# A change to a kernel

A Trainium2 kernel in raw Bass. Each change is traced through the code before it is run; then its result is given, and at the end why.

## The inputs

From the reference program:

~~~python
D_MODEL = 1024
BATCH = 1
SEQ = 256
DEPTH = 2
HEAD_DIM = 64
Q_BLOCK = 128
GLA_HEADS = 4
GLA_DK = 64
GLA_DV = 128
GLA_GATE_RANK = 16
GLA_GATE_TAU = 16.0
GLA_CHUNK = 64
DSA_HEADS = 8
IDX_HEADS = 8
IDX_DIM = 64
DSA_TOPK_MAX = 256
FOX_HEADS = 8
FORGET_BIAS_MEAN = 2.0
DIL_HEADS = 8
DIL_PATTERNS = ((128, 1), (512, 4), (2048, 16))
REL_BUCKETS = 32
REL_MAX_DIST = 2048
REL_HEADS = 8
D_FF = 2816
N_EXPERTS = 8
TOP_K = 2
D_FF_EXPERT = 3584
ALPHA = (2 * DEPTH) ** 0.25
BETA = (8 * DEPTH) ** -0.25
LN_EPS = 1e-5
AB_SPLITS = (GLA_HEADS * GLA_DK, GLA_HEADS * GLA_DK, GLA_HEADS * GLA_DV, GLA_HEADS * GLA_DV, GLA_GATE_RANK,
             DSA_HEADS * HEAD_DIM, DSA_HEADS * HEAD_DIM, DSA_HEADS * HEAD_DIM,
             IDX_HEADS * IDX_DIM, IDX_DIM, IDX_HEADS)
CD_SPLITS = (FOX_HEADS * HEAD_DIM, FOX_HEADS * HEAD_DIM, FOX_HEADS * HEAD_DIM, FOX_HEADS,
             DIL_HEADS * HEAD_DIM, DIL_HEADS * HEAD_DIM, DIL_HEADS * HEAD_DIM)
W_AB = sum(AB_SPLITS)
def setup_inputs(seed=0):
    out = dict(first_inputs(seed))
    for name, value in second_inputs(seed + 1).items():
        if name != "x":
            out[name + "_2"] = value
    return out
def setup_inputs(seed=0):
    import zlib
    import numpy as np
    out = dict(_drawn_inputs(seed))
    spreads = {}
    factors = {'b_gate_a': 4.054,
     'g_norm_a': 8.0,
     'b_forget': 33.664,
     'mix_norm_g_2': 5.167,
     'conv_b_2': 9.813,
     'conv_ln_g_2': 18.81,
     'conv_ln_b_2': 19.562,
     'ffn_norm_g_2': 3.972,
     'final_norm_g_2': 7.738}
    for name, (base, spread) in spreads.items():
        noise = np.random.default_rng([zlib.crc32(name.encode()), seed]).standard_normal(out[name].shape)
        drawn = base * np.exp(spread * noise) if base else spread * noise
        out[name] = jnp.asarray(drawn.astype(out[name].dtype))
    for name, factor in factors.items():
        out[name] = (out[name] * factor).astype(out[name].dtype)
    return out
~~~

## The kernel

This version passes the check below. Parts that the changes do not touch are left out, as marked.

~~~python
import concourse.bass as bass
from concourse import mybir
from contextlib import ExitStack
F32 = mybir.dt.float32
F32R = mybir.dt.float32r
I32 = mybir.dt.int32
U32 = mybir.dt.uint32
ALU = mybir.AluOpType
ACT = mybir.ActivationFunctionType
AX = mybir.AxisListType
P = 128
T = 256
TT = T // P
D = 1024
KT = D // P
H = 8
HD = 64
TOPK = 64
F_DENSE = 2816
F_MOE = 3584
FC = 256
NE = 8
UNITS = 6
UW = 2048
ALPHA = 4.0 ** 0.25
NEG = -1e30
TAKEN = -3e38
REL = 384
CONV = 31
LN_EPS = 1e-5
# ... lines 31 to 36 stand in the diff
FM = 512
NCH_M = F_MOE // FM
L_BODY = 6 * NCH_M
AHEAD = 3
LENGTHS = [18 + 3 * NCH_D + 16, 11 + 3 * NCH_D]
def up_unit(c):
    return 4 * c if c < 2 else 6 * c - 4
def turn_unit(c):
    return up_unit(c + 1) if c < NCH_M - 1 else L_BODY - 5
SILU_AT = [up_unit(c) + 1 + AHEAD for c in range(NCH_M)]
GATE_AT = [up_unit(c) + 3 + AHEAD for c in range(NCH_M)]
COPY_AT = [turn_unit(c) + AHEAD + (c < NCH_M - 1) for c in range(NCH_M)]
TURNED_AT = 13
DISPATCH_AT = 20
GATHERED_AT = up_unit(NCH_M - 1) + 4 + AHEAD
ROWS_AT = 27
HOMES_AT = 16
CD_SCORES = [0, 1, 2, 3, 4, 5, 6, 7, 10, 11, 12, 13, 16, 17, 18, 19]
# ... lines 55 to 89 left out
def build(nc, x_in, ln_g, ln_b, rel_table, w_in_ab, w_gate_a, b_gate_a, g_norm_a, w_out_ab, w_in_cd,
# ... lines 91 to 93 left out
          c_ident, c_cum, c_causal, c_iota, c_onehot, c_rowsel, c_token, out):
    ctx = ExitStack()
    with ctx:
        def sb(name, shape, dt=F32):
            return ctx.enter_context(nc.sbuf_tensor(name, shape, dt))
        def sem(name):
            return ctx.enter_context(nc.semaphore(name))
# ... lines 101 to 122 left out
        third_low_at = nc.sbuf_base
        tq = sb("tq", [P, 4, T])
        nr = sb("nr", [P, TT, 512])
        wl3 = nc.alloc_sbuf_tensor_at("wl3", [P, UW], F32R, offset=third_low_at)
        tk = sb("tk", [P, 4, T])
        nv = sb("nv", [P, TT, 512])
        ta = sb("ta", [P, 4, T])
        tb = sb("tb", [P, 4, T])
        nw = sb("nw", [P, TT, 512])
        wgate = nw[0:16, 0, 0:256]
        bgate = nw[0:1, 1, 0:256]
        nt = tb[0:24, 0, :]
        kiT = sb("kiT", [P, T])
        wi = sb("wi", [P, TT, 8])
        score_at = nc.sbuf_base
        score = sb("score", [P, TT, T])
        keymask = nc.alloc_sbuf_tensor_at("keymask", [P, TT, T], F32R, offset=score_at)
        lg = sb("lg", [P, 2, 512])
        third_at = nc.sbuf_base
        pr = sb("pr", [P, 2, 512])
        pT = sb("pT", [P, 2, 512])
        wh3 = nc.alloc_sbuf_tensor_at("wh3", [P, UW], F32R, offset=third_at)
# ... lines 145 to 151 stand in the diff
        trip_i = sb("trip_i", [1, 1], I32)
        half = sb("half", [P, 8])
        table = sb("table", [P, 2 * NE + 1, 6])
        cur = sb("cur", [P, 6])
        slotg = sb("slotg", [P, 1])
        spin = sb("spin", [P, P], F32R)
        psum = ctx.enter_context(nc.psum_tensor("psum", [P, 8, 512], F32))
        bank = [psum[:, i, :] for i in range(8)]
        rel_rows = nc.dram_tensor("rel_rows", (3, H, REL), F32, kind="Internal").ap()
        rel_dram = nc.dram_tensor("rel_scratch", (3, P, H, REL), F32, kind="Internal").ap()
        x_rows = nc.dram_tensor("x_rows", (T, D), F32, kind="Internal").ap()
        sum_rows = nc.dram_tensor("sum_rows", (T + P, D), F32, kind="Internal").ap()
        uf = u.rearrange("p t d -> p (t d)")
        onehot = uf[0:33, 0:3 * REL].rearrange("p (a n) -> p a n", a=3)
        relrow = gA.rearrange("p h n -> p (h n)")[0:8, 0:3 * REL].rearrange("p (a n) -> p a n", a=3)
        gz = pr[:, 0, :].rearrange("p (t n) -> p t n", t=2)
        ga_ = pr[:, 1, :].rearrange("p (t n) -> p t n", t=2)
        yf = y.rearrange("p t d -> p (t d)")
        gq, gk, gqo = (yf[:, 512 * i:512 * i + 512].rearrange("p (c t) -> p c t", c=2) for i in range(3))
        gko = pr.rearrange("p i n -> p (i n)")[:, 0:768].rearrange("p (c t) -> p c t", c=2)
        wnraw = yf[:, 0:KT * NARROW]
        def early(w):
            return w[:, 0:KT * 152].rearrange("p (k n) -> p k n", k=KT)
        def later(w):
            return w[:, KT * 152:KT * NARROW].rearrange("p (k n) -> p k n", k=KT)
# ... lines 177 to 183 stand in the diff
        mixg = lg.rearrange("p a n -> p (a n)")
        hs = tk[:, 0:2, :]
        hn = tk[:, 2:4, :]
        mTh, mTl = (w[:, 0:8 * P].rearrange("p (c f t) -> p c f t", c=2, f=4) for w in (wnh, wnl))
        mh = tk.rearrange("p c t -> p (c t)")[:, 0:FM]
        mg = tk.rearrange("p c t -> p (c t)")[:, FM:2 * FM]
        upper_half = [wh[:, 0, :], wh[:, 1, :], wh3[:, :]]
        lower_half = [wl[:, 0, :], wl[:, 1, :], wl3[:, :]]
        disp = nv[:, 0, 0:T].rearrange("p (t j) -> p t j", t=TT)
        dispT = nv[:, 1, 0:T]
        token_of = topi[:, 0:1]
        home = topi[:, 8:9]
        ye = y[:, 0, :]
        spare_row = small[:, 74:75]
        from_spare = small[:, 188:190]
        xe = ta.rearrange("p c t -> p (c t)")
        negmax = small[:, 0:8]
        rsum = small[:, 8:40]
# ... lines 202 to 224 left out
        nfT = gnat[0:8, 0, :]
# ... lines 226 to 234 left out
        ident_in = sem("ident_in")
        x_in_sem = [sem("x_in_0"), sem("x_in_1")]
        small_in = sem("small_in")
        ln_in = sem("norm_weights")
        late_in = sem("late_constants")
        rel_out = sem("rel_rows_out")
        rel_spread = [sem(f"rel_rows_spread_{i}") for i in range(3)]
        rel_in = [sem(f"rel_bias_in_{i}") for i in range(3)]
        rel_ready = sem("rel_row_ready")
        tr_done = sem("transposed")
        tr_evac = sem("transposed_upper")
        tr_low = sem("transposed_lower")
        step_done = sem("step_done")
        step_evac = sem("step_copied")
        idx_scores = sem("indexer_scores")
        idx_relu = sem("indexer_relu")
        idx_acc = sem("indexer_summed")
# ... lines 252 to 257 stand in the diff
        gla_A = sem("gla_products")
        gla_Am = sem("gla_products_masked")
        gla_o = sem("gla_out")
        gla_sq = sem("gla_squares")
        gla_done = sem("gla_normed")
        a_scores = sem("scores_ready")
        a_max = sem("max_ready")
        a_exp = sem("probs_ready")
        a_tr = sem("probs_transposed")
        a_pT = sem("probs_copied")
        a_pv = sem("probs_used")
        a_done = sem("heads_normed")
        o_turned = sem("mixer_out_transposed")
        o_high = sem("mixer_out_upper")
        o_low = sem("mixer_out_lower")
        sums_done = sem("sums_ready")
        sums_evac = sem("sums_copied")
        sums_ready = sem("norm_row_sums_ready")
# ... lines 276 to 448 left out
        def _(pe):
            halves = Split()
            steps = [0]
# ... lines 452 to 467 left out
            def keep_busy(n, b):
                for _ in range(n):
                    pe.matmul(bank[b].rearrange("p (a j) -> p a j", a=4), spin[:, :], spin[:, :].unsqueeze(1).broadcast_to([P, 4, P]),
                              start=True, stop=True)
# ... lines 472 to 477 left out
            def step_bank():
                j = steps[0]
                steps[0] += 1
                if j >= 2:
                    pe.wait_ge(step_evac, j - 1)
                return bank[6 + j % 2]
            def proj_transposed(middle=None):
                ps = step_bank()
                h_, l_ = split_unit("cols")
                for c in range(2):
# ... lines 488 to 490 left out
                    for k in range(KT):
                        need(k)
                        last = thirds(ps[:, c * T:(c + 1) * T], (h_[:, k, n], l_[:, k, n]), (xTh[:, k, :], xTl[:, k, :]),
# ... lines 494 to 496 left out
            def proj_natural(middle=None):
                ps = step_bank()
                h_, l_ = split_unit("cols")
                for t in range(TT):
# ... lines 501 to 503 left out
                    for k in range(KT):
                        last = thirds(ps[:, t * 256:(t + 1) * 256], (h_[:, k, :], l_[:, k, :]), (xTh[:, k, m], xTl[:, k, m]),
# ... lines 506 to 508 left out
            def narrow(part, c0, n):
                ps = step_bank()
                for k in range(KT):
                    need(k)
                    last = thirds(ps[0:n, 0:T], (part(wnh)[:, k, c0:c0 + n], part(wnl)[:, k, c0:c0 + n]), (xTh[:, k, :], xTl[:, k, :]),
                                  k == 0, k == KT - 1)
                last.then_inc(step_done, 1)
                pe.wait_ge(step_evac, steps[0])
                ps = step_bank()
                for t in range(TT):
                    last = pe.transpose(ps[:, t * n:(t + 1) * n], nt[0:n, t * P:(t + 1) * P], ident[0:n, 0:n])
                last.then_inc(step_done, 1)
            def transposes(src, n=None, ks=range(KT), spins=(0, 0, 0)):
                for t in range(TT):
                    keep_busy(spins[t], 5 * t)
# ... lines 524 to 533 left out
                keep_busy(spins[2], 5)
                fresh.append((trs[0], ks))
                trs[0] += len(ks) // 2
            def need(k):
                if fresh and k % 2 == 0:
                    before, ks = fresh[0]
                    pe.wait_ge(tr_low, before + (k - ks[0]) // 2 + 1)
                    if k == ks[-1] - 1:
                        fresh.clear()
            projected = {}
            def group_scores(g, q, k, forget=False, masked=False):
                G, t, hp, n = step_of(g)
                if g % 4 == 0:
                    pe.wait_ge(step_evac, projected["k", G])
                if g > 0:
                    pe.wait_ge(a_max, g)
                for hh in range(2):
                    rows = slice(HD * hh, HD * hh + HD)
                    o = bank[hh][:, 0:n]
                    last = pe.matmul(o, q[rows, hp, t * P:(t + 1) * P], k[rows, hp, 0:n], start=True, stop=not (forget or masked))
                    first_of(last)
# ... lines 555 to 561 stand in the diff
                pe.wait_ge(a_exp, g + 1)
                if before > 0:
                    pe.wait_ge(a_pT, before)
                for hh in range(2):
                    for s in range(t + 1):
                        last = pe.transpose(to[:, (2 * hh + s) * P:(2 * hh + s + 1) * P],
                                            pr[:, g % 2, hh * T + s * P:hh * T + (s + 1) * P], ident[:, :])
                        first_of(last)
                last.then_inc(a_tr, 1)
            def group_values(g, v, to, freed_by):
                G, t, hp, n = step_of(g)
                pe.wait_ge(a_pT, g + 1)
                if g % 4 == 0:
                    pe.wait_ge(step_evac, projected["v", G])
                    if freed_by > 0:
                        pe.wait_ge(a_done, freed_by)
                for hh in range(2):
                    h = 2 * hp + hh
                    o = t * 256 + (2 * (g % 2) + hh) * HD
                    for s in range(t + 1):
                        last = pe.matmul(to[:, o:o + HD], pT[:, g % 2, (2 * hh + s) * P:(2 * hh + s + 1) * P],
                                         v[:, s, h * HD:(h + 1) * HD], start=(s == 0), stop=(s == t))
                        first_of(last)
                last.then_inc(a_pv, 1)
            def trio_scores(g):
                G, r = trio_of(g)
                if r == 0:
                    pe.wait_ge(step_evac, projected["k", G])
                pe.wait_ge(a_max, g)
                for pair in range(2 if r == 0 else 1):
                    hp = 2 * (G % 2) + (pair if r == 0 else r - 1)
                    for hh in range(2):
                        rows = slice(HD * hh, HD * hh + HD)
                        if r == 0:
                            last = pe.matmul(bank[hh][:, pair * P:(pair + 1) * P], tq[rows, hp, 0:P], tk[rows, hp, 0:P],
                                             start=True, stop=True)
                        else:
                            last = pe.matmul(bank[hh][:, 0:T], tq[rows, hp, P:T], tk[rows, hp, :], start=True, stop=True)
# ... lines 600 to 609 left out
            def trio_values(g):
                G, r = trio_of(g)
                pe.wait_ge(a_pT, g + 1)
                if r == 0:
                    pe.wait_ge(step_evac, projected["v", G])
                    pe.wait_ge(a_done, G)
                for h in range(4) if r == 0 else range(2 * r - 2, 2 * r):
                    t = int(r > 0)
                    for s in range(t + 1):
                        c = (2 * (h % 2) + s if t else h) * P
                        d = (4 * (G % 2) + h) * HD
                        last = pe.matmul(bank[3][:, t * 256 + h * HD:t * 256 + (h + 1) * HD], pT[:, g % 2, c:c + P],
                                         nv[:, s, d:d + HD], start=(s == 0), stop=(s == t))
# ... lines 623 to 651 left out
            def up(s, ft, shift=0):
                for w in range(2):
                    h_, l_ = split_unit("cols")
                    for f in range(2):
                        ps = bank[2 * w + f]
# ... lines 657 to 659 left out
                        for k in range(KT):
                            need(k)
                            first_of(pe.matmul(ps.rearrange("p (a t) -> p a t", a=2), h_[:, k, m], xT_both[:, :, k, :],
                                               start=k == 0, stop=False))
                            last = pe.matmul(ps[:, 0:T], l_[:, k, m], xTh[:, k, :], start=False, stop=k == KT - 1)
# ... lines 665 to 698 left out
            keep_busy(8, 0)
# ... lines 700 to 702 left out
            for i, w in enumerate((0, 0, 1)):
                if i == 2:
                    keep_busy(6, 5)
                ps = step_bank()
                pe.matmul(ps[0:8, 0:REL], rel[:, w, :], onehot[:, i, :], start=True, stop=True).then_inc(step_done, 1)
            keep_busy(4, 5)
# ... lines 709 to 711 left out
            for c0, n in ((0, 24), (24, P)):
                ps = step_bank()
                for k in range(KT):
                    last = thirds(ps[0:n, 0:T], (early(wnh)[:, k, c0:c0 + n], early(wnl)[:, k, c0:c0 + n]),
                                  (xTh[:, k, :], xTl[:, k, :]), k == 0, k == KT - 1)
                last.then_inc(step_done, 1)
            pe.wait_ge(step_evac, steps[0] - 1)
            ps = step_bank()
            for t in range(TT):
                last = pe.transpose(ps[:, t * 24:(t + 1) * 24], nt[0:24, t * P:(t + 1) * P], ident[0:24, 0:24])
            last.then_inc(step_done, 1)
            pe.wait_ge(consts_in, CONSTS)
            ps = step_bank()
            for t in range(TT):
                pe.matmul(ps[:, t * T:(t + 1) * T], nt[0:16, t * P:(t + 1) * P], wgate[:, :], start=True, stop=False)
                last = pe.matmul(ps[:, t * T:(t + 1) * T], ones[0:1, :], bgate[:, :], start=False, stop=True)
            last.then_inc(step_done, 1)
            def index_scores(i):
                t, hp, n = i // 4, i % 4, P * (i // 4 + 1)
                if i == 0:
                    pe.wait_ge(step_evac, 8)
                else:
                    pe.wait_ge(idx_relu, i)
                for hh in range(2):
                    rows = slice(HD * hh, HD * hh + HD)
                    last = pe.matmul(bank[hh][:, 0:n], ta[rows, hp, t * P:(t + 1) * P], kiT[rows, 0:n], start=True, stop=True)
                    first_of(last)
                last.then_inc(idx_scores, 1)
            def gate_sums():
                pe.wait_ge(ls_b, 1)
                ps = step_bank()
                for c in range(2):
                    for t in range(TT):
                        last = pe.matmul(ps[:, c * T:(c + 1) * T], gnat[:, t, c * P:(c + 1) * P], cum[:, t, :],
# ... lines 746 to 748 left out
            def gla_products():
                pe.wait_ge(idx_relu, 8)
                pe.wait_ge(gla_ops, 1)
                for h in range(4):
                    r, c = slice(HD * (h % 2), HD * (h % 2) + HD), h // 2
# ... lines 754 to 767 left out
            def gla_outputs():
                pe.wait_ge(gla_Am, 4)
                pe.wait_ge(step_evac, 14)
# ... lines 771 to 797 left out
            for w in range(2, AB_UNITS):
# ... lines 799 to 803 left out
                if w in (7, 12):
                    projected["k", w // 12] = steps[0]
                if w in (8, 13):
                    projected["v", w // 13] = steps[0]
                if w == 3:
                    gate_sums()
                ab_gap(2 * w - 3)
            pe.wait_ge(step_evac, steps[0])
            for j in range(4):
                out_unit(j, j + 1, (lambda: ab_gap(24 + 2 * j)) if j < 3 else None)
                if j < 3:
                    ab_gap(25 + 2 * j)
            transposes(x, 1, spins=(16, 5, 2))
            ffn(0)
            transposes(x, 2, spins=(16, 5, 2))
            narrow(later, 0, 8)
            def cd_gap(i):
                for s in at(CD_SCORES, i):
                    if s == 8:
# ... lines 823 to 828 stand in the diff
                        group_scores(CD_FIRST + s, ta, tb)
                for s in at(CD_TURNED, i):
                    g = CD_FIRST + s
                    group_turn(g, bank[2] if s >= 12 else bank[2 + s % 2], g if s >= 13 else g - 1)
                for s in at(CD_VALUES, i):
                    group_values(CD_FIRST + s, nv if s < 8 else nw, bank[(4, 5, 4, 3)[s // 4]], 1 + s // 4)
                for j in at(CD_OUT_TURNED, i):
                    turn_out(j, bank[(1, 0, 0, 1)[j]], 2 + j + 1, CD_FIRST + (8, 12, 16, 16)[j])
            for w in range(12):
                middle = (lambda: cd_gap(2 * w - 6)) if w >= 3 else None
                if w % 3 < 2:
                    proj_transposed(middle)
                else:
                    proj_natural(middle)
                if w % 3 > 0:
                    projected["kv"[w % 3 - 1], CD_FIRST // 4 + w // 3] = steps[0]
                if w >= 3:
                    cd_gap(2 * w - 5)
                if w == 2:
                    pe.wait_ge(ls_b, 2)
                    ps = step_bank()
                    for t in range(TT):
                        last = pe.matmul(ps[0:8, 0:T], lf[:, t * 8:(t + 1) * 8], cum[:, t, :], start=(t == 0), stop=(t == 1))
# ... lines 852 to 860 stand in the diff
                out_unit(j, 4 + j + 1, (lambda: cd_gap(18 + 2 * j)) if j < 3 else None)
                if j < 3:
                    cd_gap(19 + 2 * j)
            transposes(x, 3, spins=(16, 5, 2))
            pe.wait_ge(sums_evac, sums[0])
            narrow(later, 8, 8)
            keep_busy(9, 5)
            pe.wait_ge(route_ready, 1)
            ps = step_bank()
            pe.matmul(ps[:, 0:8], cum[:, 0, 0:P], chosen[:, 0:8], start=True, stop=True)
            pe.matmul(ps[:, 8:16], cum[:, 0, P:T], chosen[:, 0:8], start=True, stop=False)
            pe.matmul(ps[:, 8:16], cum[:, 1, P:T], chosen[:, 8:16], start=False, stop=True)
            pe.matmul(ps[0:1, 16:24], ones[:, 0:1], chosen[:, 0:8], start=True, stop=False)
            pe.matmul(ps[0:1, 16:24], ones[:, 0:1], chosen[:, 8:16], start=False, stop=True).then_inc(step_done, 1)
            def gather(n):
                pe.wait_ge(disp_ready, n)
                for k in range(KT):
                    for t in range(TT):
# ... lines 879 to 904 left out
            keep_busy(11, 5)
            pe.wait_ge(step_evac, steps[0])
            gather(1)
            keep_busy(5, 5)
# ... lines 909 to 956 left out
            assert halves.n == LENGTHS[0]
            assert not freed
# ... lines 959 to 985 left out
            pe.wait_ge(late_in, 80)
            for i in range(4):
                if i == 0:
                    ps = step_bank()
                last = pe.transpose(ps[:, i * 32:(i + 1) * 32], convw[:, i * P:(i + 1) * P], ident[0:32, 0:32])
# ... lines 991 to 1003 left out
            for w in range(10):
# ... lines 1005 to 1011 left out
                if w in (5, 8):
                    projected["k", 6 + w // 8] = steps[0]
                if w in (6, 9):
                    projected["v", 6 + w // 9] = steps[0]
                if w >= 2:
                    b2_gap(2 * w - 3)
            pe.wait_ge(step_evac, steps[0])
# ... lines 1019 to 1040 left out
        def _(act):
            steps = [0]
# ... lines 1043 to 1051 left out
            def upper(after=None, count=0):
# ... lines 1053 to 1059 left out
                act.activation(upper_half[i], ring[:, u_, :], ACT.Copy).then_inc(hi_ready[s_], 1)
            def copy_transposed(gs=range(4)):
                for g in gs:
                    trs[0] += 1
                    act.wait_ge(tr_done, trs[0])
                    act.activation(xTh[:, 2 * g:2 * g + 2, :], bank[g].rearrange("p (k t) -> p k t", k=2),
                                   ACT.Copy).then_inc(tr_evac, 1)
            def step_out():
                j = steps[0]
                steps[0] += 1
                act.wait_ge(step_done, j + 1)
                return bank[6 + j % 2]
            def copy_step(dst, func=ACT.Copy, scale=1.0):
                act.activation(dst, step_out().rearrange("p (k t) -> p k t", k=2), func,
                               scale=scale).then_inc(step_evac, 1)
            def log_sigmoid_parts(ps, z, a):
                link(act.activation(z, ps, ACT.Copy))
                act.activation(a, z, ACT.Abs).then_inc(step_evac, 1)
                act.wait_ge(step_evac, steps[0])
                link(act.activation(a, a, ACT.Exp, scale=-1.0))
                act.activation(a, a, ACT.Ln, bias=1.0).then_inc(ls_a, 1)
            def group_exps(g):
                G, t, hp, n = step_of(g)
# ... lines 1083 to 1085 left out
                for hh in range(2):
                    col = G % 4 * 8 + t * 4 + 2 * (g % 2) + hh
                    last = act.activation(pr[:, g % 2, hh * T:hh * T + n], lg[:, g % 2, hh * T:hh * T + n],
                                          ACT.Exp, bias=negmax[:, 2 * (g % 2) + hh:2 * (g % 2) + hh + 1],
                                          accum_out=rsum[:, col:col + 1])
                last.then_inc(a_exp, 1)
            def group_copy(g, of):
# ... lines 1093 to 1098 left out
                act.activation(dst, src, ACT.Copy).then_inc(a_pT, 1)
# ... lines 1100 to 1109 left out
            def trio_copy(g):
                act.wait_ge(a_tr, g + 1)
                act.wait_ge(a_pv, g - 1)
                act.activation(pT[:, g % 2, :], bank[2][:, :], ACT.Copy).then_inc(a_pT, 1)
            def out_upper(j, of, turned):
                act.wait_ge(o_turned, turned)
                dst = uTh[:, 2 * j:2 * j + 2, :] if j < 2 else xTh[:, 2 * j:2 * j + 2, :]
                act.activation(dst, of.rearrange("p (k t) -> p k t", k=2), ACT.Copy).then_inc(o_high, 1)
            def silus(s, c, before, shift=0):
# ... lines 1119 to 1121 left out
                for f in range(2):
# ... lines 1123 to 1125 left out
                    act.activation(hs[:, f, :], bank[f][:, T:2 * T], ACT.Copy).then_inc(one_copied[s], 1)
# ... lines 1127 to 1130 left out
                for f in range(2):
# ... lines 1132 to 1134 left out
                    act.activation(hn[:, f, :], bank[2 + f][:, T:2 * T], ACT.Copy).then_inc(up_copied[s], 1)
                upper()
                for f in range(2):
# ... lines 1138 to 1140 left out
                    act.activation(hTh[:, c % 2, f, :], hn[:, f, :], ACT.Copy).then_inc(h_high[s], 1)
            shift_half = [0]
            def deviations(n, of, spare):
                for t in range(TT):
# ... lines 1145 to 1147 left out
                    link(act.activation(stat[:, c + 2:c + 3], stat[:, c + 3:c + 4], ACT.Copy, scale=1.0 / D))
                    act.activation(spare[:, t, :], of[:, t, :], ACT.Square, bias=stat[:, c + 2:c + 3], scale=-1.0,
# ... lines 1150 to 1169 left out
            act.activation(ident_r[:, :], ident[:, :], ACT.Copy)
            copy_transposed()
            upper()
            for i in range(3):
                act.activation(relrow[:, i, :], step_out()[0:8, 0:REL], ACT.Copy).then_inc(step_evac, 1)
            upper()
            act.wait_ge(small_in, 96)
            act.activation(wnh[:, :], wnraw, ACT.Copy).then_inc(narrow_hi, 1)
# ... lines 1178 to 1188 left out
            act.activation(nt[:, :], step_out()[0:24, 0:T], ACT.Copy).then_inc(step_evac, 1)
            act.activation(kiT[:, :], step_out()[:, 0:T], ACT.Copy).then_inc(step_evac, 1)
            act.activation(wi[:, :, :], step_out()[:, 0:48].rearrange("p (t n) -> p t n", t=2)[:, :, 16:24], ACT.Copy)\
               .then_inc(step_evac, 1)
            log_sigmoid_parts(step_out().rearrange("p (t n) -> p t n", t=2), gz[:, :, :], ga_[:, :, :])
# ... lines 1194 to 1200 left out
            def gla_exps(c, js):
                act.wait_ge(gla_neg, 1)
                for j in js:
# ... lines 1204 to 1206 left out
                    last = act.activation(gk[:, c, s_], gT[:, c, s_], ACT.Exp, bias=gT[:, c, mid:mid + 1], scale=-1.0)
                    if j > 0:
# ... lines 1209 to 1211 left out
                        last = act.activation(gko[:, c, o:o + 64 * j], gT[:, c, 0:64 * j], ACT.Exp,
                                              bias=gT[:, c, b_:b_ + 1], scale=-1.0)
# ... lines 1214 to 1235 left out
            for w in range(2, AB_UNITS):
# ... lines 1237 to 1239 left out
                if w == 2:
                    copy_step(tb[:, 0:2, :], scale=HD ** -0.5)
# ... lines 1242 to 1245 left out
                elif w in (6, 11):
                    copy_step(tq[:, pair, :], scale=HD ** -0.5)
# ... lines 1248 to 1254 left out
                if w == 3:
                    copy_step(gT[:, :, :], scale=1.0 / 16.0)
                    act.wait_ge(step_evac, steps[0])
# ... lines 1258 to 1272 left out
            act.activation(nt[0:8, :], step_out()[0:8, 0:T], ACT.Identity, bias=bforget[:, 0:1]).then_inc(step_evac, 1)
            log_sigmoid_parts(step_out()[:, 0:16], flz, fla)
            def cd_gap(i):
                for s in at(CD_TURNED, i):
                    group_copy(CD_FIRST + s, bank[2] if s >= 12 else bank[2 + s % 2])
                for s in at(CD_SCORES, i):
                    group_exps(CD_FIRST + s)
                for j in at(CD_OUT_TURNED, i):
                    out_upper(j, bank[(1, 0, 0, 1)[j]], 4 + j + 1)
            for w in range(12):
                q, k, v = ((tq, tk, nv), (ta, tb, nw))[w // 6]
                i = w // 3 % 2
                if w >= 3:
                    cd_gap(2 * w - 6)
                if w % 3 == 0:
                    copy_step(q[:, 2 * i:2 * i + 2, :], scale=HD ** -0.5)
                elif w % 3 == 1:
                    copy_step(k[:, 2 * i:2 * i + 2, :])
                else:
# ... lines 1292 to 1298 stand in the diff
                cd_gap(18 + 2 * j)
                upper()
                cd_gap(19 + 2 * j)
            cd_gap(22)
            upper()
            deviations(2, y, u)
            upper(a_done, 6)
            copy_transposed()
            act.activation(nt[0:8, :], step_out()[0:8, 0:T], ACT.Copy).then_inc(step_evac, 1)
            act.activation(rl, step_out()[:, 0:16], ACT.Copy).then_inc(step_evac, 1)
            act.wait_ge(gate_ask, 1)
            act.activation(e2[:, 2:4], e2[:, 0:2], ACT.Exp).then_inc(gate_got, 1)
            ps = step_out()
            link(act.activation(slot, ps[:, 0:16], ACT.Copy))
            act.activation(counts[0:1, :], ps[0:1, 16:24], ACT.Copy).then_inc(step_evac, 1)
            def gathered(n):
                for i in range(2):
                    act.wait_ge(xe_done, n * 2 + (i - 1))
                    act.activation(xTh[:, 4 * i:4 * i + 4, 0:P], bank[6 + i].rearrange("p (k t) -> p k t", k=4),
                                   ACT.Copy).then_inc(xe_ready, 1)
            def turned(n):
                act.wait_ge(pt_done, n)
                act.activation(dispT[:, :], bank[6][:, 0:T], ACT.Copy)
                act.activation(slotg[:, :], bank[7][:, 0:1], ACT.Copy).then_inc(pt_ready, 1)
# ... lines 1323 to 1330 left out
            def expert_copy(c, e):
# ... lines 1332 to 1334 left out
                act.activation(mTh[:, c % 2, :, :], bank[2 + c % 2].rearrange("p (f t) -> p f t", f=4),
                               ACT.Copy).then_inc(m_high, 1)
            def expert_out(n):
                act.wait_ge(outs_added, n * 16 + 16)
                for h_ in range(2):
                    act.activation(ye[:, h_ * 512:(h_ + 1) * 512], bank[4 + h_][:, :], ACT.Copy, scale=slotg[:, 0:1])\
                       .then_inc(ye_scaled, 1)
            assert halves.n == LENGTHS[0] + AHEAD - 1
# ... lines 1343 to 1364 left out
            def squares(waits):
                for t in range(TT):
                    for h_ in range(2):
                        s_ = slice(h_ * 512, (h_ + 1) * 512)
                        act.wait_ge(*waits[2 * t + h_])
                        act.activation(y[:, t, s_], x[:, t, s_], ACT.Square, scale=float(D) ** -0.5,
# ... lines 1371 to 1374 left out
            act.activation(cw[:, :, :], step_out()[:, 0:P].rearrange("p (c j) -> p c j", c=4), ACT.Copy)\
               .then_inc(step_evac, 1)
# ... lines 1377 to 1383 left out
            for w in range(10):
# ... lines 1385 to 1387 left out
                if w < 4:
                    copy_step((ta, tb)[w % 2][:, 2 * (w // 2):2 * (w // 2) + 2, :], (ACT.Copy, ACT.Sigmoid)[w % 2])
                elif w in (4, 7):
                    copy_step(tq[:, pair, :], scale=HD ** -0.5)
# ... lines 1392 to 1421 left out
        def _(dve):
# ... lines 1423 to 1432 left out
            def lower():
# ... lines 1434 to 1436 left out
                dve.tensor_tensor(lower_half[i], ring[:, u_, :], upper_half[i].bitcast(F32), ALU.subtract)\
                   .then_inc(taken[s_][u_], 1)
            trs = [0]
            def lower_transposed(gs=range(4)):
                for g in gs:
# ... lines 1442 to 1444 left out
                    dve.tensor_tensor(xTl[:, k, :], bank[g].rearrange("p (k t) -> p k t", k=2),
                                      xTh[:, k, :].bitcast(F32), ALU.subtract).then_inc(tr_low, 1)
# ... lines 1447 to 1469 left out
            def layer_norm(src, *sums):
# ... lines 1471 to 1481 left out
                def centred(t):
                    link(dve.scalar_tensor_tensor(src[:, t, :], src[:, t, :], stat[:, 4 * t + 2:4 * t + 3], w[:, 0, :],
                                                  ALU.subtract, ALU.mult))
# ... lines 1485 to 1533 left out
            def group_add(g, add):
                G, t, hp, n = step_of(g)
# ... lines 1536 to 1538 left out
                link(dve.tensor_tensor(pairs(lg[:, g % 2, :], n), psum[:, 0:2, 0:n], add(hp, T - n), ALU.add))
                dve.tensor_reduce(negmax[:, 2 * (g % 2):2 * (g % 2) + 2], pairs(lg[:, g % 2, :], n),
                                  AX.X, ALU.max, negate=True).then_inc(a_max, 1)
            def group_normed(G, c0, of, used=None):
# ... lines 1543 to 1545 left out
                dve.tensor_tensor(u[:, :, c0:c0 + 256].rearrange("p t (h d) -> p t h d", h=4),
                                  of.rearrange("p (t h d) -> p t h d", t=2, h=4),
                                  r.rearrange("p (t h) -> p t h", t=2).unsqueeze(3).broadcast_to([P, TT, 4, HD]),
                                  ALU.mult).then_inc(a_done, 1)
            def trio_add(g):
# ... lines 1551 to 1557 left out
                else:
                    hp = 2 * (G % 2) + r - 1
                    link(dve.tensor_tensor(pairs(lg[:, g % 2, :], T), psum[:, 0:2, 0:T], bias[:, 2 * hp:2 * hp + 2, :], ALU.add))
# ... lines 1561 to 1563 left out
            def out_lower(j, of, turned):
# ... lines 1565 to 1567 left out
                dve.tensor_tensor(low[:, k, :], of.rearrange("p (k t) -> p k t", k=2),
                                  high[:, k, :].bitcast(F32), ALU.subtract).then_inc(o_low, 1)
            def relative():
                return lambda hp, lo: bias[:, 2 * hp:2 * hp + 2, lo:T]
            def gates(s, c, before, shift=0):
# ... lines 1573 to 1587 left out
                for f in range(2):
                    dve.wait_ge(h_high[s], ft + f + 1 + shift)
                    dve.tensor_tensor(hTl[:, c % 2, f, :], hn[:, f, :], hTh[:, c % 2, f, :].bitcast(F32), ALU.subtract)\
# ... lines 1591 to 1608 left out
            def log_sigmoid(z, a, dst, n):
                dve.wait_ge(ls_a, n)
                dve.scalar_tensor_tensor(dst, z, 0.0, a, ALU.min, ALU.subtract).then_inc(ls_b, 1)
# ... lines 1612 to 1615 left out
            dve.tensor_tensor(wnl[:, :], wnraw, wnh[:, :].bitcast(F32), ALU.subtract).then_inc(narrow_lo, 1)
# ... lines 1617 to 1619 left out
            def index_sum(i):
                t, hp, n = i // 4, i % 4, P * (i // 4 + 1)
                dve.wait_ge(idx_relu, i + 1)
                for hh in range(2):
                    r = lg[:, i % 2, hh * T:hh * T + n]
                    w = wi[:, t, 2 * hp + hh:2 * hp + hh + 1]
                    if hp == 0 and hh == 0:
# ... lines 1627 to 1641 left out
            def gla_operands():
                dve.wait_ge(gla_exp, 4)
                dve.wait_ge(step_evac, 12)
# ... lines 1645 to 1657 left out
            def gla_weighted(i):
                dve.wait_ge(step_evac, 18 + i)
# ... lines 1660 to 1675 left out
            def ab_gap(i):
                if i == 4:
                    dve.wait_ge(step_evac, 12)
# ... lines 1679 to 1719 left out
            lower()
            ffn(0)
            layer_norm(y, down_done[0], NCH_D)
            lower_transposed()
            for _ in range(3):
                lower()
            log_sigmoid(flz, fla, lf, 2)
            def causally(hp, lo):
                return causal[:, lo:T].unsqueeze(1).broadcast_to([P, 2, T - lo])
            def cd_gap(i):
                for s in at(CD_SCORES, i):
                    if s == 8:
                        dve.wait_ge(rel_in[1], 16)
                    group_add(CD_FIRST + s, causally if s < 8 else relative())
                for s in at(CD_VALUES, i):
                    if s % 4 == 3:
                        group_normed(CD_FIRST // 4 + s // 4, 256 * (s // 4), bank[(4, 5, 4, 3)[s // 4]])
# ... lines 1737 to 1742 stand in the diff
                lower()
            for j in range(2):
                cd_gap(18 + 2 * j)
                cd_gap(19 + 2 * j)
                lower()
            cd_gap(22)
            halves.skip()
            layer_norm(y, sums_done, 2)
            lower_transposed()
            dve.wait_ge(step_evac, STEPS_ROUTER)
            tiles = [slice(8 * t, 8 * t + 8) for t in range(TT)]
            def both(step):
                for t, s8 in enumerate(tiles):
                    last = step(t, s8)
                link(last)
            both(lambda t, s8: dve.max(best[:, s8], rl[:, s8]))
            both(lambda t, s8: dve.max_index(topi[:, s8], best[:, s8], rl[:, s8]))
            dve.tensor_tensor(e2[:, 0:2], best[:, 1:16:8], best[:, 0:16:8], ALU.subtract).then_inc(gate_ask, 1)
# ... lines 1761 to 1775 left out
            dve.wait_ge(step_evac, STEPS_ROUTER + 1)
            for r in range(2):
                both(lambda t, s8: dve.tensor_scalar(table[:, r * 8:r * 8 + 8, t], slot[:, s8], -1.0 - P * r, None, ALU.add))
            def dispatch(e):
                dve.tensor_copy(cur[:, :], table[:, bass.ds(e, 1), :].rearrange("p a n -> p (a n)")).then_inc(cur_ready, 1)
                dve.wait_ge(cur_ready, e + 1)
                dve.scalar_tensor_tensor(from_spare, token, -float(T), cur[:, 0:2], ALU.add, ALU.subtract)
# ... lines 1783 to 1788 left out
            def lower_gathered(n):
                for i in range(2):
                    dve.wait_ge(xe_ready, n * 2 + (i - 1))
                    k = slice(4 * i, 4 * i + 4)
                    dve.tensor_tensor(xTl[:, k, 0:P], bank[6 + i].rearrange("p (k t) -> p k t", k=4),
                                      xTh[:, k, 0:P].bitcast(F32), ALU.subtract).then_inc(xe_low, 1)
# ... lines 1795 to 1825 left out
            def expert_low(c, e):
                dve.wait_ge(m_high, e * NCH_M + (c + 1))
                dve.tensor_tensor(mTl[:, c % 2, :, :], bank[2 + c % 2].rearrange("p (f t) -> p f t", f=4),
                                  mTh[:, c % 2, :, :].bitcast(F32), ALU.subtract).then_inc(m_low, 1)
            assert halves.n == LENGTHS[0] + AHEAD - 1
# ... lines 1831 to 1862 left out
            def glu():
                dve.wait_ge(step_evac, STEPS_GLU)
# ... lines 1865 to 1881 left out
            def b2_gap(i):
# ... lines 1883 to 1895 left out
                if i == 14:
                    assert all(n > m for n, m in zip(tapped[FIRST_TILE:], CONV_MOVED[FIRST_TILE:]))
# ... lines 1898 to 1910 left out
            assert tapped == [CONV] * 4
            dve.nop().then_inc(conv_done, 1)
            b2_gap(18)
            dve.wait_ge(late_in, 80)
# ... lines 1915 to 1921 left out
            for t in range(TT):
                dve.wait_ge(rs_got, asked[t])
                link(dve.scalar_tensor_tensor(nr[:, t, :], bank[1 + t][:, :], mv[:, 2 * t:2 * t + 1], convg,
                                              ALU.subtract, ALU.mult))
# ... lines 1926 to 1938 left out
        def _(pool):
# ... lines 1940 to 1958 left out
            def lower(s_, n):
# ... lines 1960 to 1962 left out
                pool.tensor_tensor(lower_half[i], ring[:, u_, :], upper_half[i].bitcast(F32), ALU.subtract)\
# ... lines 1964 to 1967 left out
                pool.wait_ge(g_chain, chain[0])
            chain = [0]
            asked = [0]
            for i in range(3):
                pool.wait_ge(step_evac, 1 + i)
                pool.dma_start(rel_rows[i], relrow[:, i, :]).then_inc(rel_out, 16)
            pool.wait_ge(rel_out, 48)
            for i in range(3):
                pool.wait_ge(step_evac, 12 + 2 * i)
                pool.dma_start(rel_dram[i], rel_rows[i].unsqueeze(0).broadcast_to([P, H, REL])).then_inc(rel_spread[i], 16)
                if i == 0:
                    bias_table(0)
            weights(0, (ln_g[0, 0:1, :], ln_b[0, 0:1, :]))
            pool.wait_ge(filled, 4)
            rstd_of(8)
            pool.wait_ge(a_done, 2)
            bias_table(1)
# ... lines 1985 to 1991 stand in the diff
            pool.wait_ge(a_done, 6)
            bias_table(2)
            pool.wait_ge(late_in, 16)
            pool.dma_start(convw[0:31, :], conv_w_2[0]).then_inc(late_in, 16)
            pool.dma_start(convw[31:32, :], conv_b_2).then_inc(late_in, 16)
            pool.dma_start(convg[:, :], conv_ln_g_2.broadcast_to([P, 512])).then_inc(late_in, 16)
            pool.dma_start(convb[:, :], conv_ln_b_2.broadcast_to([P, 512])).then_inc(late_in, 16)
            rstd_tiles()
            weights(3, (ln_g[1, 1:2, :], ln_b[1, 1:2, :]))
            pool.dma_start(mixg, mix_norm_g_2.broadcast_to([P, D])).then_inc(ln_in, 16)
            lower(0, LENGTHS[0])
            pool.dma_start(token, c_token).then_inc(token_in, 16)
            pool.dma_start(sum_rows[T:T + P, :], x[:, 0, :]).then_inc(outs_added, 16)
            for t in range(TT):
                pool.dma_start(x_rows[t * P:(t + 1) * P, :], x[:, t, :]).then_inc(x_saved, 16)
            pool.wait_ge(trip_ready, 1)
            trips = pool.value_load(trip_i[0:1, 0:1], min_val=NE, max_val=2 * NE)
# ... lines 2009 to 2032 left out
            pool.wait_ge(step_evac, STEPS_GLU + 2)
# ... lines 2034 to 2036 left out
            rstd_tiles()
            lower(1, 11)
            rstd_tiles()
            weights(6, (final_norm_g_2.rearrange("(a d) -> a d", a=1),))
            rstd_tiles()
def constants():
    import numpy as np
    t = np.arange(T)
    cum = (t[:, None] <= t[None, :]).astype(np.float32).reshape(TT, P, T).transpose(1, 0, 2)
    dist = np.arange(255, 255 - REL, -1)
    def bucket(furthest):
        d = np.maximum(dist, 1).astype(np.float32)
        far = 16 + (np.log(d / np.float32(16)) / np.float32(np.log(furthest / 16)) * np.float32(16)).astype(np.int32)
        return np.where(dist < 16, np.maximum(dist, 0), np.minimum(far, 31))
    onehot = np.stack([(bucket(f)[None, :] == np.arange(32)[:, None]) for f in (2048, 2048, 128)], 1).astype(np.float32)
    times = (dist <= 128).astype(int) + (dist % 4 == 0) + (dist % 16 == 0)
    past = dist >= 0
    plain = np.where(past, 0.0, NEG)
# ... lines 2055 to 2063 stand in the diff
        "c_cum": np.ascontiguousarray(cum),
        "c_causal": np.where(t[None, :] <= q[:, None], 0.0, NEG).astype(np.float32),
        "c_iota": np.broadcast_to(np.arange(P, dtype=np.float32), (P, P)).copy(),
        "c_onehot": onehot,
        "c_rowsel": rowsel,
        "c_token": np.ascontiguousarray(t.astype(np.float32).reshape(TT, P).T),
    }
INS = ["x", "ln_g", "ln_b", "rel_table", "w_in_ab", "w_gate_a", "b_gate_a", "g_norm_a", "w_out_ab", "w_in_cd",
       "b_forget", "w_out_cd", "w1_dense", "w3_dense", "w2_dense", "w_router", "w1_moe", "w3_moe", "w2_moe",
       "mix_norm_g_2", "w_in_2", "rel_bias_2", "conv_w_2", "conv_b_2", "conv_ln_g_2", "conv_ln_b_2", "w_out_2",
       "ffn_norm_g_2", "w_gate_2", "w_up_2", "w_down_2", "final_norm_g_2"]
def kernel(**inputs):
    import numpy as np
    import concourse.bacc as bacc
    from concourse.bass_utils import run_bass_kernel_spmd
    nc = bacc.Bacc("TRN2", target_bir_lowering=False, num_devices=1)
    arrays, args = {}, []
    for name, a in [(n, np.ascontiguousarray(inputs[n])) for n in INS] + list(constants().items()):
# ... lines 2082 to 2087 left out
~~~

## The check

Each version is built for the chip and then run in the instruction-level simulator with its race detector on. The run must end, and the outputs must be finite and agree with the reference within bounds. A version can fail by a data race, a semaphore race, a deadlock, NaN or inf, wrong values, a read of memory that it has not written, or a refusal by the build. The simulator fills memory that was never written with NaN and refuses most reads of bytes that still belong to an earlier tile.

## Change 1, to the kernel above

~~~diff
--- before.py
+++ after.py
@@ -31,6 +31,7 @@
 RMS_EPS = 1e-6
 LN_AT = [32, 64, 96, 144, 144, 160, 176]
 STEPS_ROUTER = 39
+STEPS_FORGET = 28
 CONSTS = 16 * 7
 NARROW = 168
 NCH_D = F_DENSE // FC
@@ -145,7 +146,9 @@
         gnat = sb("gnat", [P, TT, T])
         gT = sb("gT", [P, 2, T])
         ngc = sb("ngc", [P, 2, 8])
+        ga_at = nc.sbuf_base
         gA = sb("gA", [P, 4, 384])
+        forget_r = nc.alloc_sbuf_tensor_at("forget_r", [P, 8 * P + T], F32R, offset=ga_at)
         small = sb("small", [P, 256])
         rstd_t = sb("rstd", [P, 8])
         topi = sb("topi", [P, 16], U32)
@@ -177,7 +180,8 @@
         hTh, hTl = (w[:, 0:4 * T].rearrange("p (c f t) -> p c f t", c=2, f=2) for w in (wnh, wnl))
         uTh, uTl = (w[:, 0:4 * T].rearrange("p (k t) -> p k t", k=4) for w in (wnh, wnl))
         gaf = gA.rearrange("p h n -> p (h n)")
-        rowsel = gaf[0:8, 0:8 * P].rearrange("p (h t) -> p h t", h=8)
+        rowsel = forget_r[0:40, 0:8 * P].rearrange("p (h t) -> p h t", h=8)
+        forgets = forget_r[0:40, 8 * P:8 * P + T]
         convw = gT.rearrange("p c t -> p (c t)")[0:32, :]
         convg = score.rearrange("p t n -> p (t n)")
         convb = gnat.rearrange("p t n -> p (t n)")
@@ -252,6 +256,7 @@
         mask_ready = sem("key_mask_ready")
         ls_a = sem("log_sigmoid_parts")
         ls_b = sem("log_sigmoid_ready")
+        forget_low = sem("forget_lower")
         gla_neg = sem("gla_negated")
         gla_exp = sem("gla_exponentials")
         gla_ops = sem("gla_operands")
@@ -555,7 +560,7 @@
                     if masked:
                         last = pe.matmul(o, ident_r[:, :], keymask[:, t, 0:n], start=False, stop=True)
                     if forget:
-                        last = pe.matmul(o, rowsel[:, 2 * hp + hh, :], nfT[:, 0:n], start=False, stop=True)
+                        last = pe.matmul(o, rowsel[:, 2 * hp + hh, :], forgets[:, 0:n], start=False, stop=True)
                 last.then_inc(a_scores, 1)
             def group_turn(g, to, before):
                 G, t, hp, n = step_of(g)
@@ -823,6 +828,9 @@
                         pe.wait_ge(o_low, 5)
                     if s == 12:
                         pe.wait_ge(o_low, 6)
+                    if s == 0:
+                        pe.wait_ge(late_in, 16)
+                        pe.wait_ge(forget_low, 1)
                     if s < 8:
                         group_scores(CD_FIRST + s, tq, tk, forget=True)
                     else:
@@ -852,9 +860,6 @@
                         if t == 0:
                             first_of(last)
                     last.then_inc(step_done, 1)
-                    keep_busy(8, 0)
-                    pe.wait_ge(step_evac, steps[0])
-                    pe.wait_ge(late_in, 16)
             pe.wait_ge(step_evac, steps[0])
             pe.wait_ge(a_done, 5)
             for j in range(4):
@@ -1292,7 +1297,11 @@
                     copy_step(v[:, :, 256 * i:256 * i + 256])
                 upper()
                 if w == 2:
-                    act.activation(nfT, step_out()[0:8, 0:T], ACT.Copy, scale=-1.0).then_inc(step_evac, 1)
+                    ps = step_out()
+                    act.wait_ge(late_in, 16)
+                    act.activation(forgets[0:8, :], ps[0:8, 0:T], ACT.Copy, scale=-1.0)
+                    act.activation(nfT, ps[0:8, 0:T], ACT.Copy, scale=-1.0).then_inc(step_evac, 1)
+                    assert steps[0] == STEPS_FORGET
                 if w >= 3:
                     cd_gap(2 * w - 5)
             for j in range(2):
@@ -1737,6 +1746,8 @@
                 for j in at(CD_OUT_TURNED, i):
                     out_lower(j, bank[(1, 0, 0, 1)[j]], 4 + j + 1)
             lower()
+            dve.wait_ge(step_evac, STEPS_FORGET)
+            dve.tensor_tensor(forgets[32:40, :], nfT, forgets[0:8, :].bitcast(F32), ALU.subtract).then_inc(forget_low, 1)
             for w in range(3, 12):
                 cd_gap(2 * w - 6)
                 cd_gap(2 * w - 5)
@@ -1985,7 +1996,7 @@
             lower(0, 18)
             rstd_tiles()
             weights(1, (ln_g[0, 1:2, :], ln_b[0, 1:2, :]))
-            pool.dma_start(rowsel[:, :, :], c_rowsel).then_inc(late_in, 16)
+            pool.dma_start(forget_r[0:40, :], c_rowsel.bitcast(F32R)).then_inc(late_in, 16)
             lower(0, 18 + 3 * NCH_D)
             rstd_tiles()
             weights(2, (ln_g[1, 0:1, :], ln_b[1, 0:1, :]))
@@ -2055,9 +2066,10 @@
     dilated = np.where(past & (times > 0), np.log(np.maximum(times, 1)), NEG)
     rowadd = np.stack([plain, dilated, plain])[None].astype(np.float32)
     onehot = np.ascontiguousarray(np.concatenate([onehot, rowadd], 0))
-    rowsel = np.zeros((8, 8, P), np.float32)
+    rowsel = np.zeros((40, 8 * P + T), np.float32)
     for h in range(8):
-        rowsel[h, h] = 1
+        for row in (h, 32 + h):
+            rowsel[row, h * P:(h + 1) * P] = 1
     q = P + np.arange(P)
     return {
         "c_ident": np.eye(P, dtype=np.float32),
~~~

### Trace

1. The hunks, in order.
- `STEPS_FORGET = 28`: a new count on `step_evac`.
- `forget_r`: an F32R tensor [128, 1280] placed at `ga_at`, over `gA` [128, 4, 384].
- `rowsel` becomes rows 0:40, columns 0:1024 of `forget_r`; `forgets` is rows 0:40, columns 1024:1280.
- `forget_low`: a new semaphore.
- `group_scores`: the moving operand `nfT` becomes `forgets`.
- PE `cd_gap`: at s == 0 it gains waits on `late_in` 16 and `forget_low` 1.
- PE at w == 2: loses `keep_busy(8, 0)`, the `step_evac` wait and the `late_in` wait.
- ACT at w == 2: waits `late_in`, then reads one PSUM step twice, into `forgets[0:8]` and `nfT`.
- DVE: a new subtract into `forgets[32:40]`.
- Pool: the DMA now covers 40 × 1280.
- `constants`: `rowsel` has shape (40, 1280), with ones in rows h and 32 + h.

2. Placement. `gA` is 4·384 = 1536 words, 6144 bytes per partition; `forget_r` is 8·128 + 256 = 1280 words, 5120 bytes. It ends inside `gA`, because `ga_at` is read immediately before `gA` is allocated. No space is added. `gaf` has no other printed reader; lines 202 to 224 are left out, so whether a name besides `relrow` lies in columns 1024 to 1279 is not shown.

3. Does the larger DMA overwrite live `gA` data? The old copy covered 8 rows and 1024 columns; the new one reaches rows 0 to 39 and part of head 3 (columns 1152 to 1279). The earlier users are `relrow`, whose rows go out through `rel_out` and are awaited at 48, and the first mixer's products. On Pool the DMA follows `pool.wait_ge(a_done, 2)`, `lower(0, 18)`, `rstd_tiles()` and `weights(1, ...)`. That `rstd_tiles` serves the norm after the first mixer's output projection, which needs the mixer's outputs and therefore the products of all four heads. The old readers have ended by then.

4. Source and shape of the DMA. The constant is (40, 1280) and the target `forget_r[0:40, :]` is [40, 1280]. `c_rowsel.bitcast(F32R)` works on an argument like `final_norm_g_2`, on which `.rearrange` is called, so a view method is available. The DMA page of the Trainium skill says a float32r destination always counts as a cast and that casts must be issued from GpSimd; `pool.dma_start` is that queue. The values are 0 and 1, exact under any rounding.

5. Who writes all the operand's rows? The contraction runs over partitions 0 to 39. `rowsel` is complete from the DMA. In `forgets`, the DMA puts zeros in all 40 rows, ACT replaces 0 to 7 and DVE replaces 32 to 39, leaving 8 to 31 as zeros on both sides. Head h selects rows h and 32 + h, giving upper plus lower. Nothing unwritten is multiplied.

6. Could the DMA land after ACT or DVE wrote? ACT executes `act.wait_ge(late_in, 16)` before its first write. DVE waits `step_evac` 28, which ACT raises after that wait, so its write follows too. The four further `late_in` DMAs come after `pool.wait_ge(a_done, 6)` and `pool.wait_ge(late_in, 16)`. Up to these new waits the first 16 can come only from this DMA. PE's wait at s == 0 precedes the heads that raise `a_done` to 6. No other increment can satisfy them early.

7. Is 28 the right count? PE's steps: three relative rows (3), narrow products of 24 and 128 columns (5), a transpose (6), the gate (7). The first projection's units 0 to 13 give 14 more (21), `gate_sums` one (22), `narrow(later, 0, 8)` two (24), w = 0, 1, 2 three (27), and the forget sums are number 28. Cross-check: w = 3 to 11 adds nine (37), `narrow(later, 8, 8)` adds two (39), and `STEPS_ROUTER` is 39. The assert in ACT holds.

8. Does `step_evac` cover the first ACT write, which has no increment? The write to `forgets[0:8]` comes before the `nfT` copy that increments. The TensorE page of the Trainium skill describes ACT's queue as strict FIFO, and the completing second copy is behind the first. The two copies share only a PSUM source, so there is no read-after-write between them. DVE then reads both results after 28.

9. PSUM reuse. The forget step is index 27, bank 6 + 1 = 7. Index 28 (w = 3) uses bank 6 and waits `step_evac` 27, that is, w = 2's copy. Index 29 returns to bank 7 and waits 28, raised after both ACT reads. No collision arises on either bank.

10. What did the removed waits cover? The `step_evac` wait made `nfT` visible; PE no longer reads `nfT`, and `forget_low` comes after DVE's subtract. The `late_in` wait is moved to s == 0. The projections `tk`, `tq` and `nv` are held by `projected["k", G]` and `projected["v", G]` at g % 4 == 0; w = 1's count also covers w = 0's `tq` copy. `keep_busy(8, 0)` wrote throwaway products to bank 0. The first scores into banks 0 and 1 come after `need(k)` in `narrow` waited for all `tr_low`, DVE's last read of those transposed banks, and after `a_max`. Nothing that relied on the block is left bare.

11. Is there a cycle? PE, in the middle of w = 3, calls `cd_gap(0)`: s = 0, waiting `forget_low` 1. DVE raises it after its fourth `lower()` and after `step_evac` 28, before its own `cd_gap(0)`. ACT raises 28 at w = 2, before its `cd_gap(0)`, needing PE's step 28. PE issues that step after `ls_b` 2, which DVE raises in `log_sigmoid` before the fourth `lower()`. That `lower()` needs an ACT upper half; the `upper()` at w = 2 stands before ACT's `step_out`. How the ring's units are shared between DVE and Pool is in left-out lines, but the fourth `lower()` stood ahead of the same gap already and its inputs are not moved behind anything new. `late_in` comes from Pool around the first feed-forward, needing nothing from here. The chain runs one way.

12. The DVE operands. `nfT` is [8, 256] at partition 0 of `gnat`; `forgets[0:8, :].bitcast(F32)` is [8, 256], also at partition 0. The VectorE page of the Trainium skill warns of two SBUF inputs starting in different quadrants; these share quadrant 0. The output starts at partition 32, a quadrant start, and only the inputs count for that hang. Input and output bytes are disjoint.

13. The matmul. `rowsel[:, h, :]` [40, 128] and `forgets[:, 0:n]` [40, n], n = 128 or 256, are both F32R and both start at partition 0. They continue a group opened by the F32 query-key product, with start False. The `masked` branch does so with `ident_r` and `keymask`, both F32R. The output fits one bank.

14. Values. `forgets[0:8]` is −sum rounded to F32R; the subtract stores the remainder; selecting both with ones restores the sum nearly to fp32, with the same sign as before. `nfT` has no later printed reader, and the `convb` DMA into `gnat` waits for `a_done` 6, after DVE's read.

15. Weighing. No printed fault remains. The riskiest new access is DVE's read and write of `forgets`, over bytes that DMA and ACT also write; `dve.wait_ge(step_evac, STEPS_FORGET)`, behind ACT's `late_in` wait, closes it. Residual doubt lies in the left-out names around `gaf` and in how the build treats the bitcast DMA. The forecast is that the version passes.

Verdict before the run: it passes the check (chance of passing: 83 in 100).

### Result

The version failed with a data race.

~~~text
PsumBankConflict: PSUM bank conflict (core 0): PE WRITE(psum) and the earlier PE WRITE(psum) both use PSUM bank 1, partitions 0-31, and nothing orders them: the earlier instruction is PE instruction #2264 and engine PE is only synchronized with PE instructions through #2237. PSUM collision: two Tensor Engine matmuls from different row tiles (stationary operands at SBUF partitions 64 and 0, tiling mode 64x128) write the same PSUM bank quadrant (partitions 0-127 and 0-127) without ordering. The PE array runs different row tiles of one tiling mode concurrently; on trn2 this is NRT error 1004 (PSUM_COLLISION) at 4 or more fp32 columns per matmul and silently wrong sums at 1-2 columns.
Prior Instruction I-2688 :  PE Matmult out=[dt.float32@psum_set+512:[[4096, 128], [1, 128]]] in=[dt.float32@tk_set+65536:[[1024, 64], [1, 128]], dt.float32@tq_set+65536:[[1024, 64], [1, 128]]] start_tensor_calc=True stop_tensor_calc=False tile_size=(64, 128) tile_position=(64, 0) 
Current Instruction I-2689 :  PE Matmult out=[dt.float32@psum_set+512:[[4096, 128], [1, 128]]] in=[dt.float32r@forget_r_52_set+1024:[[1280, 40], [1, 128]], dt.float32r@forget_r_52_set+128:[[1280, 40], [1, 128]]] start_tensor_calc=False stop_tensor_calc=True tile_size=(64, 128) tile_position=(0, 0)  update:S[scores_ready]++1
~~~

## Trying a fix

The message names two TensorE writes to PSUM bank 1, both in tiling mode 64x128. I-2688 is the query-key product of `group_scores` for hh = 1: `rows` is 64:128, so its row tile is (64, 0). I-2689 is the `forget` matmul: `rowsel` and `forgets` now span 40 partitions from 0, which needs a 64-row tile at (0, 0). Queue order does not order different row tiles of one mode in one bank. Eight rows fitted a 32-row tile, another mode; placing the lower part at 32:40 set off the fault. Step 13 checked the start partitions, not the tile size. The repair needs more than 64 contraction rows, hence a full-height tile like that of the `masked` branch. Moving the lower part to 64:72 gives this with one matmul. For hh = 0 both row tiles start at 0.

~~~diff
--- before.py
+++ after.py
@@ -181,6 +181,6 @@
         uTh, uTl = (w[:, 0:4 * T].rearrange("p (k t) -> p k t", k=4) for w in (wnh, wnl))
         gaf = gA.rearrange("p h n -> p (h n)")
-        rowsel = forget_r[0:40, 0:8 * P].rearrange("p (h t) -> p h t", h=8)
-        forgets = forget_r[0:40, 8 * P:8 * P + T]
+        rowsel = forget_r[0:72, 0:8 * P].rearrange("p (h t) -> p h t", h=8)
+        forgets = forget_r[0:72, 8 * P:8 * P + T]
         convw = gT.rearrange("p c t -> p (c t)")[0:32, :]
         convg = score.rearrange("p t n -> p (t n)")
@@ -1748,5 +1748,5 @@
             lower()
             dve.wait_ge(step_evac, STEPS_FORGET)
-            dve.tensor_tensor(forgets[32:40, :], nfT, forgets[0:8, :].bitcast(F32), ALU.subtract).then_inc(forget_low, 1)
+            dve.tensor_tensor(forgets[64:72, :], nfT, forgets[0:8, :].bitcast(F32), ALU.subtract).then_inc(forget_low, 1)
             for w in range(3, 12):
                 cd_gap(2 * w - 6)
@@ -1997,5 +1997,5 @@
             rstd_tiles()
             weights(1, (ln_g[0, 1:2, :], ln_b[0, 1:2, :]))
-            pool.dma_start(forget_r[0:40, :], c_rowsel.bitcast(F32R)).then_inc(late_in, 16)
+            pool.dma_start(forget_r[0:72, :], c_rowsel.bitcast(F32R)).then_inc(late_in, 16)
             lower(0, 18 + 3 * NCH_D)
             rstd_tiles()
@@ -2067,7 +2067,7 @@
     rowadd = np.stack([plain, dilated, plain])[None].astype(np.float32)
     onehot = np.ascontiguousarray(np.concatenate([onehot, rowadd], 0))
-    rowsel = np.zeros((40, 8 * P + T), np.float32)
+    rowsel = np.zeros((72, 8 * P + T), np.float32)
     for h in range(8):
-        for row in (h, 32 + h):
+        for row in (h, 64 + h):
             rowsel[row, h * P:(h + 1) * P] = 1
     q = P + np.arange(P)
~~~

Seventy-two rows from partition 0 need a 128-row tile, so the `forget` matmul leaves mode 64x128 and resembles the `masked` product that follows the same query-key matmuls. The DMA fills rows 8:64 with zeros on both sides, and the selector meets the lower part at 64 + h. The columns and semaphore counts stay. The new risk is the DMA's reach into rows 40:72 of `gA`; a left-out reader there, or a later fault hidden so far, could still fail the run, but neither seems likely. Chance of passing: 86 in 100.

The patched version passed the check.

The pass confirms that a 72-row contraction from partition 0 ends the conflict and leaves the values within bounds; the patched version was not run on a chip. It cures the fault and adds no wait. "The repair needs more than 64 contraction rows" is too narrow: sharing the score product's row tile would also do. The price is 32 more rows in the constant, the DMA and the contraction. No other printed place needs mending.

## Why change 1 failed

The deciding rule is in the message, and the PSUM page agrees: two TensorE writes from different row tiles of one tiling mode must not meet in one bank and quadrant without ordering. Before the change the forget product had 8 stationary rows; these likely took a smaller tile, hence another mode, which protected the pair.

The fault is real on a chip too: the PSUM page measured error 1004 for such writes at four or more columns, and here there are 128.

The trace in hindsight. Step 13 went wrong. It says the operands "both start at partition 0" and closes with "The output fits one bank." It compared the start partition of `rowsel` only with that of `forgets`, never with that of the matmul that opens the group, whose operands are `q[rows, hp, t * P:(t + 1) * P]` and `k[rows, hp, 0:n]`.

It also treated the growth from 8 to 40 rows as a matter of the sum alone and did not work out the tile. The PSUM page's warning about row tiles was not applied. The comparison with the `masked` branch matched only dtypes; `ident_r` is set from `ident[:, :]`, and `c_ident` is `np.eye(P, ...)`, so it spans 128 rows.

Step 15's "No printed fault remains" falls with it. So does its choice of DVE's access to `forgets` as the riskiest one: the patched version keeps that access behind the same wait, with the output moved to rows 64 to 71, and passes. The count of 28 in step 7 is not contradicted: the build passed its assert.

To carry over. When a change alters the row count or start partition of one matmul in an accumulation group, work out the row tile and tiling mode of every matmul writing that bank, for each value of the loop index. On trn2, different row tiles of one mode must not write the same bank and quadrant without ordering.
